# A change to a kernel

A Trainium2 kernel in raw Bass. Each change is traced through the code before it is run; then its result is given, and at the end why.

## The inputs

From the reference program:

~~~python
D_MODEL = 1024
BATCH = 1
SEQ = 256
DEPTH = 1
N_HEADS = 16
N_KV_GROUPS = 4
HEADS_PER_GROUP = N_HEADS // N_KV_GROUPS
D_QK = 96
D_V = 64
CMP_BLOCK = 32
CMP_STRIDE = 16
CMP_HIDDEN = 256
SLC_BLOCK = 64
SLC_TOPN = 16
SLC_QUERY_BLOCK = 64
WINDOW = 512
WIN_QUERY_BLOCK = 128
ATTN_SCALE = D_QK ** -0.5
FORCE_BONUS = 1e6
N_BUCKETS = 32
MAX_DISTANCE = 128
CONV_CHANNELS = D_MODEL
CONV_WIDTH = 31
PEER_HEADS = 8
PEER_NKEYS = 128
PEER_EXPERTS = PEER_NKEYS * PEER_NKEYS
PEER_DQ = 256
PEER_TOPK = 16
PEER_TOKEN_BLOCK = 128
Q_COLS = N_HEADS * D_QK
K_COLS = N_KV_GROUPS * D_QK
V_COLS = N_KV_GROUPS * D_V
NSA_GATE_COLS = 3 * N_HEADS
GLU_COLS = 2 * CONV_CHANNELS
MERGE_COLS = 2 * D_MODEL
IN_SPLITS = (Q_COLS, K_COLS, K_COLS, K_COLS, V_COLS, V_COLS, V_COLS, NSA_GATE_COLS, GLU_COLS, MERGE_COLS)
IN_COLS = sum(IN_SPLITS)
NORM_EPS = 1e-6
NEG_INF = -1e30
kernel_name = 'hybrid_nsa_conformer_peer_block'
~~~

The reference program's inputs, by name, type and shape:

~~~text
x: float32 [1, 256, 1024]
c: float32 [1, 1024]
w_ada: float32 [1, 1024, 6144]
b_ada: float32 [1, 6144]
g_pre_mix: float32 [1, 1024]
g_post_mix: float32 [1, 1024]
g_pre_ffn: float32 [1, 1024]
g_post_ffn: float32 [1, 1024]
rel_table: float32 [32, 16]
w_in: float32 [1, 1024, 7600]
cmp_w1k: float32 [1, 3072, 256]
cmp_w2k: float32 [1, 256, 96]
cmp_pos_k: float32 [1, 32, 96]
cmp_w1v: float32 [1, 2048, 256]
cmp_w2v: float32 [1, 256, 64]
cmp_pos_v: float32 [1, 32, 64]
w_attn_out: float32 [1, 1024, 1024]
conv_w: float32 [1, 31, 1, 1024]
conv_b: float32 [1, 1024]
conv_ln_g: float32 [1, 1024]
conv_ln_b: float32 [1, 1024]
w_conv_out: float32 [1, 1024, 1024]
w_out: float32 [1, 1024, 1024]
peer_wq: float32 [1, 1024, 2048]
peer_subkeys: float32 [1, 8, 2, 128, 128]
peer_u: float32 [1, 16384, 1024]
peer_v: float32 [1, 16384, 1024]
~~~

## The kernel

This version passes the check below. Parts that the changes do not touch are left out, as marked.

~~~python
from contextlib import ExitStack
import numpy as np
import concourse.bass as bass
from concourse import mybir
F32 = mybir.dt.float32
F32R = mybir.dt.float32r
I32 = mybir.dt.int32
U32 = mybir.dt.uint32
ALU = mybir.AluOpType
ACT = mybir.ActivationFunctionType
AX = mybir.AxisListType.X
P = 128
D = 1024
DT = D // P
SEQ = 256
TT = SEQ // P
HEADS = 16
GROUPS = 4
REP = HEADS // GROUPS
DQK = 96
DV = 64
CMP_L = 32
CMP_ST = 16
NCMP = SEQ // CMP_ST - 1
NBLK = SEQ // CMP_ST
NFAR = (P - CMP_L) // CMP_ST + 1
NCG = GROUPS * NBLK - 1
HID = 256
SCALE = DQK ** -0.5
BUCKETS = 32
MAXDIST = 128
TAPS = 31
PADT = TAPS - 1
PH = 8
NK = 128
TOPK = 16
NE = PH * TOPK
REV = 2 * SEQ - 1
EPS = 1e-6
NEG = -1e30
RING = 4
SPLITS = 2
ROUND = 8
CH = 8
CPT = NE // CH
HU = 1
SEG = HU * TOPK // CH
UNITS = TT * CPT // SEG
T_GLU, T_MERGE, T_GROUP, T_V, T_CO, T_AO, T_OUT, T_WQ, TILES = 0, 16, 32, 64, 72, 80, 88, 96, 112
EARLY = 4
T_PLAIN = T_WQ + EARLY
T_REV, T_W1 = 28, 64
M_CHUNK0 = 12
C_BADA, C_GPM, C_GOM, C_GPF, C_GOF, C_CB, C_LG, C_LB, C_CW = 0, 48, 56, 64, 72, 80, 88, 96, 104
NCOLS = C_CW + TAPS * DT
VHALF = (2 * GROUPS * DV + 3 * HEADS) // 2
class Chain:
    def __init__(self, eng, sem):
        self.eng, self.sem, self.n, self.k = eng, sem, 0, 0
    def add(self, ins):
        ins.then_inc(self.sem, 1)
        self.k += 1
        return self.n + self.k
    def link(self, ins):
        self.eng.wait_ge(self.sem, self.add(ins))
    def enter(self, i, per):
        self.base, self.per = self.n + self.k, per
        self.n, self.k = self.base + i * per, 0
    def leave(self, times):
        assert self.k == self.per, self.k
        self.n, self.k = self.base + self.per * times, 0
def build(nc, a, out):
    ctx = ExitStack()
    with ctx:
        def sb(name, shape, dt=F32):
            return ctx.enter_context(nc.sbuf_tensor(name, shape, dt))
        def sem(name):
            return ctx.enter_context(nc.semaphore(name))
        arena = sb("arena", [P, 16, D])
        ring = arena[:, 0:RING, :]
        front = arena[:, 4:8, :].rearrange("p a b -> p (a b)")
        upad_ = front[:, 0:DT * (PADT + SEQ)]
        vcf = front[:, DT * (PADT + SEQ):DT * (PADT + SEQ) + GROUPS * SEQ]
        vcT = vcf.rearrange("p (g t) -> p g t", g=GROUPS)
        adaw = arena[:, 8:16, :]
        adaw0 = arena[:, 0:8, :]
        w1 = arena[:, 8:16, :].rearrange("p a b -> p (a b)").rearrange("p (l n) -> p l n", n=HID)
        early = arena[:, 12:16, :]
        urow = arena[:, 8:16, :]
        x = sb("x", [P, TT, D])
        whi = sb("whi", [P, SPLITS, D], F32R)
        wlo = sb("wlo", [P, SPLITS, D], F32R)
        xhi = sb("xhi", [P, DT, SEQ], F32R)
        xlo = sb("xlo", [P, DT, SEQ], F32R)
        qT = sb("qT", [P, HEADS, SEQ])
        kT_ = sb("kT", [P, GROUPS * 3 * SEQ])
        kT = kT_[:, :].rearrange("p (g b t) -> p g b t", g=GROUPS, b=3)
        subk = kT_[:, 0:2 * PH * NK].rearrange("p (m k) -> p m k", k=NK)
        V = sb("V", [P, TT, 2 * GROUPS * DV])
        gates = sb("gates", [P, TT, 3, HEADS])
        upad = upad_.rearrange("p (j t) -> p j t", j=DT)
        y = sb("y", [P, DT, SEQ])
        yf = y[:, :, :].rearrange("p a b -> p (a b)")
        swork = yf[:, 0:512].rearrange("p (m k) -> p m k", k=NK)
        cand = yf[:, 512:1024].rearrange("p (h c) -> p h c", h=2)
        cwork = yf[:, 1024:1536].rearrange("p (h c) -> p h c", h=2)
        oneh = yf[:, 1536:1536 + 2 * TOPK * TOPK].rearrange("p (u e c) -> p u e c", u=2, c=TOPK)
        sig = sb("sig", [P, 2 * DT, SEQ])
        h2 = sig[:, 0:8, :].rearrange("p a b -> p (a b)").rearrange("p (t d) -> p t d", t=TT)
        tb = arena[:, 8:12, :].rearrange("p a b -> p (a b)").rearrange("p (h t) -> p h t", h=HEADS)
        qf = qT[:, :, :].rearrange("p a b -> p (a b)")
        rows = [qf[:, v * D:(v + 1) * D] for v in range(3)] + [V[:, :, :].rearrange("p a b -> p (a b)")]
        query = qT[:, 0:4, :]
        h2T = qT[:, 4:12, :]
        sc = sb("sc", [P, 4096])
        xs = sc[:, 0:2048].rearrange("p (t d) -> p t d", t=TT)
        ohr = sc[0:BUCKETS + 1, 2048:2560]
        cact = sc[:, 3072:4096]
        kcA, kcB, vcAB = (sc[:, 1024 * i:1024 * i + 1024] for i in range(3))
        attn = xs
        ssb = sc[:, :].rearrange("p (t m k) -> p t m k", t=TT, k=NK)
        S_ = sb("S", [P, 2 * 2 * SEQ])
        S = S_[:, :].rearrange("p (u b t) -> p u b t", u=2, b=2)
        revsb = S_[0:HEADS, 0:512]
        wide = S_[:, :].rearrange("p (j t) -> p j t", j=DT)
        junk = sc[:, 0:1024]
        PT = sb("PT", [P, 2, 512])
        tmp = PT[:, :, :].rearrange("p a b -> p (a b)")
        scaled = [tmp, sc[:, 1024:2048]]
        PcT = sb("PcT", [P, 512])
        htok = PcT[0:NCG, :].rearrange("p (u n) -> p u n", u=2)
        vrows = [arena[:, s, :] for s in range(4, 8)] + [S_[:, :], tmp, kT_[:, 2 * PH * NK:2 * PH * NK + D],
                                                         qf[:, 12 * SEQ:16 * SEQ]]
        cols = sb("cols", [P, NCOLS])
        mod = sb("mod", [P, 48])
        modst = sb("modst", [P, 8])
        A1 = sb("A1", [P, DT])
        vec4 = sb("vec4", [P, 4, DT])
        table = sb("table", [BUCKETS + 1, HEADS])
        posk = sb("posk", [P, CMP_L])
        posv = sb("posv", [P, CMP_ST])
        w2k = sb("w2k", [P, 2, DQK])
        w2v = sb("w2v", [P, 2, DV])
        hidk = sb("hidk", [P, 2, 64])
        hidv = sb("hidv", [P, 2, 64])
        kcT = sb("kcT", [DQK, NCG])
        vcv = sb("vcv", [NCMP, GROUPS * DV])
        tbc = sb("tbc", [P, TT, HEADS, NCMP])
        Sc = sb("Sc", [P, REP, NCMP])
        nmc = sb("nmc", [P, REP])
        nm = sb("nm", [P, 2, 2])
        Z = sb("Z", [P, 2, REP, 3])
        rz = sb("rz", [P, REP, 3])
        coef = sb("coef", [P, REP, 3])
        otmp = sb("otmp", [P, 2, 2 * 3 * DV])
        ident = sb("ident", [P, P])
        ones = sb("ones", [P, P])
        iota16 = sb("iota16", [P, TOPK])
        rowok = sb("rowok", [P, 1])
        eps = sb("eps", [P, 1])
        ss = sb("ss", [P, 8])
        std = sb("std", [P, 8])
        rstd = sb("rstd", [P, 8])
        stdc = sb("stdc", [P, SEQ])
        EU = SEG * CH
        v16 = sb("v16", [P, 2 * HU, TOPK])
        i16 = sb("i16", [P, 2 * HU, TOPK], U32)
        i16f = sb("i16f", [P, 2 * HU, TOPK])
        t16 = sb("t16", [P, HU, TOPK])
        p16 = sb("p16", [P, EU], U32)
        pa = sb("pa", [P, 2, TOPK], U32)
        paf = sb("paf", [P, 2, TOPK])
        e12 = sb("e12", [P, 2, TOPK])
        idx = sb("idx", [P, TT * CPT, CH], I32)
        wgt = sb("wgt", [P, TT * CPT, CH])
        wsum = sb("wsum", [P, HU])
        stage = sb("stage", [P, SEG, CH], I32)
        dot = sb("dot", [P, 2, CH])
        gl = sb("gl", [P, 2, CH])
        cf = sb("cf", [P, 2, CH])
        diag = sig[:, 8:16, :].rearrange("p a b -> p (a b)").rearrange("p (u s c) -> p u s c", u=2, s=CH)
        pb = ctx.enter_context(nc.psum_tensor("pb", [P, 8, 512], F32))
        s_x, s_c, s_cols, s_tbl, s_oh, s_small = (sem(n) for n in
                                                  ("x_in", "c_in", "cols_in", "table_in", "onehot_in", "small_in"))
        ring_in = [sem(f"ring_in{i}") for i in range(RING)]
        ada_in1 = [sem(f"ada_in1_{i}") for i in range(8)]
        ada_in = [sem(f"ada_in{i}") for i in range(8)]
        ada_more = [sem(f"ada_more{i}") for i in range(8)]
        rev_out, tb_in, w1_in, sub_in = sem("rev_out"), sem("tb_in"), sem("w1_in"), sem("sub_in")
        ring_used, ada_used = sem("ring_used"), sem("ada_used")
        w_hi, w_lo, x_hi, x_lo = sem("w_hi"), sem("w_lo"), sem("x_hi"), sem("x_lo")
        v_sc = sem("v_sc")
        early_in = [sem(f"early_in{i}") for i in range(EARLY)]
        g_const, g_rowok, g_chain = sem("g_const"), sem("g_rowok"), sem("g_chain")
        a_c, a_ss, a_std, a_rev = (sem(n) for n in ("a_c", "a_ss", "a_std", "a_rev"))
        a_evac, a_v, a_gk, a_hk, a_kc, a_gv, a_hv, a_vc, a_stdc, a_z = (
            sem(n) for n in ("a_evac", "a_v", "a_gk", "a_hk", "a_kc", "a_gv", "a_hv", "a_vc", "a_stdc", "a_z"))
        p_tk, p_tv, w1v_in = sem("p_tk"), sem("p_tv"), sem("w1v_in")
        a_cexp, a_exp, a_pt, a_pct, a_row, a_h2T, a_q, a_wexp = (
            sem(n) for n in ("a_cexp", "a_exp", "a_pt", "a_pct", "a_row", "a_h2T", "a_q", "a_wexp"))
        a_s = sem("a_s")
        a_turn, a_gl, a_dg = sem("a_turn"), sem("a_gl"), sem("a_dg")
        p_rev, p_xT, p_mean, p_var, p_hk, p_kc, p_hv, p_vc = (
            sem(n) for n in ("p_rev", "p_xT", "p_mean", "p_var", "p_hk", "p_kc",
                             "p_hv", "p_vc"))
        p_cs, p_s, p_t, p_ct, p_o, p_at, p_row, p_h2T, p_sc = (
            sem(n) for n in ("p_cs", "p_s", "p_t", "p_ct", "p_o", "p_at", "p_row", "p_h2T",
                             "p_sc"))
        v_chain, v_xs, v_hT, v_y, v_pos, v_sq, v_yn, v_zb = (
            sem(n) for n in ("v_chain", "v_xs", "v_hT", "v_y", "v_pos", "v_sq", "v_yn", "v_zb"))
        v_cs, v_csub, v_st, v_mx, v_coef, v_o, v_at, v_m, v_row, v_x2, v_h2 = (
            sem(n) for n in ("v_cs", "v_csub", "v_st", "v_mx", "v_coef", "v_o", "v_at", "v_m", "v_row", "v_x2",
                             "v_h2"))
        v_idx, v_wsub, v_cf, v_out = sem("v_idx"), sem("v_wsub"), sem("v_cf"), sem("v_out")
        u_in = [sem(f"u_in{i}") for i in range(CH)]
        v_in = [sem(f"v_in{i}") for i in range(CH)]
        u_free, v_free, g_staged, g_turn = sem("u_free"), sem("v_free"), sem("g_staged"), sem("g_turn")
        o_done = sem("o_done")
        rev_dram = nc.dram_tensor("rev_scratch", (HEADS, P, REV), F32).ap()
        def group_of(gi):
            return divmod(gi, GROUPS)
        def unit_keys(n):
            tt, g = group_of(n // REP)
            return tt, g * REP + n % REP, g, n % REP, P * (tt + 1)
        NU = TT * HEADS
        block = ctx.enter_context(nc.Block())
        @block.sync
        def _(sp):
            sp.dma_start(cact, a["c"].partition_broadcast(P)).then_inc(s_c, 16)
            sp.dma_start(cols[:, :], a["cols"]).then_inc(s_cols, 16)
            sp.dma_start(x[:, :, :], a["x"].rearrange("(t p) d -> p t d", p=P)).then_inc(s_x, 16)
            for s in range(8):
                sp.dma_start(adaw0[:, s, :], a["w_ada"][s]).then_inc(ada_in[s], 16)
            for s in range(8):
                sp.dma_start(adaw[:, s, :], a["w_ada"][8 + s]).then_inc(ada_in1[s], 16)
            sp.dma_start(table[0:BUCKETS, :], a["rel_table"]).then_inc(s_tbl, 16)
            for s in range(RING):
                sp.wait_ge(ada_used, s + 1)
                sp.dma_start(ring[:, s, :], a["w_stream"][s]).then_inc(ring_in[s], 16)
            sp.dma_start(ohr, a["onehot_rev"]).then_inc(s_oh, 16)
            sp.dma_start(posk[:, :], a["pos_k"]).then_inc(s_small, 16)
            sp.dma_start(posv[:, :], a["pos_v"]).then_inc(s_small, 16)
            sp.dma_start(w2k[:, :, :], a["w2k"]).then_inc(s_small, 16)
            sp.dma_start(w2v[:, :, :], a["w2v"]).then_inc(s_small, 16)
            def load(r, s):
                sp.wait_ge(w_lo, (r - 1) * RING + s + 1)
                sp.dma_start(ring[:, s, :], a["w_stream"][r * RING + s]).then_inc(ring_in[s], 16)
            def load_rounds(first, last):
                with sp.Fori(first, last) as r:
                    for s in range(RING):
                        load(r, s)
            load_rounds(1, T_REV // RING)
            sp.wait_ge(a_rev, 1)
            for i in range(8):
                load(T_REV // RING + i // RING, i % RING)
                hs = slice(2 * i, 2 * i + 2)
                sp.dma_start(rev_dram[hs], revsb[hs, 0:REV].unsqueeze(1).broadcast_to((2, P, REV))
                             ).then_inc(rev_out, 16)
            load_rounds(T_REV // RING + 2, T_W1 // RING)
            for tile in range(T_W1, T_W1 + 12):
                load(tile // RING, tile % RING)
                i = tile - T_W1 - 2
                if i == 0:
                    sp.wait_ge(ada_used, 48)
                if 0 <= i < 8:
                    ls = slice(i * CMP_L // 8, (i + 1) * CMP_L // 8)
                    sp.dma_start(w1[:, ls, :], a["w1k"][:, ls, :]).then_inc(w1_in, 16)
            load_rounds(T_W1 // RING + 3, T_AO // RING + 1)
            sp.wait_ge(p_hk, 2)
            for m in range(EARLY):
                sp.dma_start(early[:, m, :], a["w_stream"][T_WQ + m]).then_inc(early_in[m], 16)
            load_rounds(T_AO // RING + 1, T_WQ // RING)
            for s in range(RING):
                sp.wait_ge(w_lo, T_WQ - RING + s + 1)
                sp.dma_start(ring[:, s, :], a["w_stream"][T_PLAIN + s]).then_inc(ring_in[s], 16)
            with sp.Fori(T_PLAIN // RING + 1, TILES // RING) as r:
                for s in range(RING):
                    sp.wait_ge(ring_used, (r - 1) * RING + s + 1)
                    sp.dma_start(ring[:, s, :], a["w_stream"][r * RING + s]).then_inc(ring_in[s], 16)
            for t in range(TT):
                sp.wait_ge(v_out, t + 1)
                sp.dma_start(out[t * P:(t + 1) * P, :], x[:, t, :]).then_inc(o_done, 16)
            sp.wait_ge(o_done, 16 * TT)
        @block.gpsimd
        def _(g):
            g_ch = Chain(g, g_chain)
            g_ch.link(nc.gpsimd.memset(table[BUCKETS:BUCKETS + 1, :], NEG))
            nc.gpsimd.memset(eps[:, :], EPS).then_inc(g_const, 1)
            nc.gpsimd.memset(ones[:, :], 1.0 / D).then_inc(g_const, 1)
            g_ch.link(nc.gpsimd.memset(ident[:, :], 0.0))
            nc.gpsimd.affine_select(out=ident[:, :], in_=ident[:, :], compare_op=ALU.not_equal, fill=1.0, base=0,
                                    pattern=[[-1, P]], channel_multiplier=1).then_inc(g_const, 1)
            nc.gpsimd.iota(iota16[:, :], pattern=[[1, TOPK]], base=0, channel_multiplier=0,
                           allow_small_or_imprecise_dtypes=True).then_inc(g_const, 1)
            nc.gpsimd.memset(tbc[:, 0, :, NFAR:NCMP], NEG).then_inc(g_rowok, 1)
            g_ch.link(nc.gpsimd.memset(rowok[:, :], 1.0))
            nc.gpsimd.affine_select(out=rowok[:, :], in_=rowok[:, :], compare_op=ALU.is_ge, fill=0.0,
                                    base=-(CMP_L - 1), pattern=[[0, 1]], channel_multiplier=1).then_inc(g_rowok, 1)
            def split_lo(slot, tile, n=D, src=ring):
                g.wait_ge(w_hi, tile + 1)
                g.sem_inc(g_turn, 1)
                nc.gpsimd.tensor_tensor(wlo[:, slot % SPLITS, 0:n], src[:, slot % RING, 0:n],
                                        whi[:, slot % SPLITS, 0:n].bitcast(F32), ALU.subtract).then_inc(w_lo, 1)
            def split_rounds(first, last, n=D):
                with g.Fori(first, last) as r:
                    for s in range(ROUND):
                        split_lo(s, r * ROUND + s, n)
            split_rounds(0, T_V // ROUND)
            split_rounds(T_V // ROUND, T_CO // ROUND, 2 * VHALF)
            for s in range(SPLITS):
                split_lo(s, T_CO + s)
            g.wait_ge(p_hk, 1)
            g.dma_start(w1[:, 0:CMP_ST, :], a["w1v"]).then_inc(w1v_in, 16)
            g.wait_ge(rev_out, 128)
            g.wait_ge(p_hv, 1)
            g.dma_start(tb, bass.AP(rev_dram.tensor, P - 1, [[REV - 1, P], [P * REV, HEADS], [1, SEQ]])
                        ).then_inc(tb_in, 16)
            for s in range(SPLITS, ROUND):
                split_lo(s, T_CO + s)
            for s in range(SPLITS):
                split_lo(s, T_AO + s)
            g.wait_ge(p_s, NU)
            g.dma_start(subk, a["subkeys"]).then_inc(sub_in, 16)
            for s in range(SPLITS, ROUND):
                split_lo(s, T_AO + s)
            split_rounds(T_OUT // ROUND, T_WQ // ROUND)
            for m in range(EARLY):
                split_lo(m, T_WQ + m, src=early)
            g.wait_ge(v_st, NU)
            g.wait_ge(v_m, DT)
            with g.Fori(0, UNITS) as k:
                g.wait_ge(v_idx, k + 1)
                g.sem_inc(g_turn, 1)
                for b in range(SEG):
                    c = k * SEG + b
                    nc.gpsimd.tensor_copy(stage[:, b, :], idx[:, c, :]).then_inc(g_staged, 1)
                    g.wait_ge(g_staged, c + 1)
                    g.sem_inc(g_turn, 1)
                    for s in range(CH):
                        g.wait_ge(u_free, c * CH + (s + 1))
                        g.sem_inc(g_turn, 1)
                        nc.gpsimd.indirect_dma_start(
                            out=urow[:, s, :], out_offset=None, in_=a["peer_u"],
                            in_offset=bass.IndirectOffsetOnAxis(ap=stage[:, b, s:s + 1], axis=0),
                        ).then_inc(u_in[s], 16)
                    for s in range(CH):
                        g.wait_ge(v_free, c * CH + (s + 1))
                        g.sem_inc(g_turn, 1)
                        nc.gpsimd.indirect_dma_start(
                            out=vrows[s], out_offset=None, in_=a["peer_v"],
                            in_offset=bass.IndirectOffsetOnAxis(ap=stage[:, b, s:s + 1], axis=0),
                        ).then_inc(v_in[s], 16)
        @block.tensor
        def _(pe):
            mm = nc.tensor.matmul
            pe.sem_inc(v_free, CH)
            pe.wait_ge(g_const, 4)
            pe.wait_ge(v_xs, TT)
            for j in range(DT):
                for t in range(TT):
                    o = (j % 2) * SEQ + t * P
                    last = nc.tensor.transpose(pb[:, 4 + j // 2, o:o + P], xs[:, t, j * P:(j + 1) * P], ident[:, :])
                if j % 2:
                    last.then_inc(p_xT, 1)
            def column_tile(bank, slot, tile, ready=None):
                w = slot % SPLITS
                pe.wait_ge(w_hi, tile + 1)
                for k in range(DT):
                    if ready is not None:
                        pe.wait_ge(x_hi, ready + k + 1)
                    mm(pb[:, bank, 0:SEQ], whi[:, w, k * P:(k + 1) * P], xhi[:, k, :], start=(k == 0), stop=False)
                for k in range(DT):
                    if ready is not None:
                        pe.wait_ge(x_lo, ready + k + 1)
                    mm(pb[:, bank, 0:SEQ], whi[:, w, k * P:(k + 1) * P], xlo[:, k, :], start=False, stop=False)
                pe.wait_ge(w_lo, tile + 1)
                for k in range(DT):
                    last = mm(pb[:, bank, 0:SEQ], wlo[:, w, k * P:(k + 1) * P], xhi[:, k, :],
                              start=False, stop=(k == DT - 1))
                last.then_inc(ring_used, 1)
            def column_round(r, first=False):
                for s in range(ROUND):
                    if not first or s >= 4:
                        pe.wait_ge(a_evac, r * ROUND + (s - 3))
                    column_tile(s % 4, s, r * ROUND + s, ready=0 if first and s == 0 else None)
            column_round(0, first=True)
            pe.wait_ge(s_tbl, 16)
            pe.wait_ge(s_oh, 16)
            mm(pb[0:HEADS, 4, :], table[:, :], ohr, start=True, stop=True).then_inc(p_rev, 1)
            column_round(1)
            with pe.Fori(T_MERGE // ROUND, T_V // ROUND) as r:
                column_round(r)
            def token_tile(k, tile, banks, width):
                w = k % SPLITS
                pe.wait_ge(w_hi, tile + 1)
                for xp, wp in ((xhi, whi), (xlo, whi), (xhi, wlo)):
                    if wp is wlo:
                        pe.wait_ge(w_lo, tile + 1)
                    for t in range(TT):
                        for hf in range(2):
                            last = mm(pb[:, banks[t] + hf, 0:width], xp[:, k, t * P:(t + 1) * P],
                                      wp[:, w, hf * width:(hf + 1) * width],
                                      start=(k == 0 and xp is xhi and wp is whi), stop=(k == DT - 1 and wp is wlo))
                last.then_inc(ring_used, 1)
            pe.wait_ge(a_evac, T_V)
            for k in range(DT):
                token_tile(k, T_V + k, (0, 2), VHALF)
            pe.wait_ge(v_y, 2)
            for k in range(DT):
                last = mm(pb[:, 4, 0:SEQ], ones[:, :], y[:, k, :], start=(k == 0), stop=(k == DT - 1))
            last.then_inc(p_mean, 1)
            pe.wait_ge(w1_in, 128)
            pe.wait_ge(v_pos, 4)
            for l in range(CMP_L):
                src = kcA if l < CMP_ST else kcB
                last = mm(pb[0:NCG, 5, 0:HID], src[:, l:l + (NCG - 1) * CMP_ST + 1:CMP_ST], w1[:, l, :],
                          start=(l == 0), stop=(l == CMP_L - 1))
                if l == CMP_ST - 1:
                    last.then_inc(p_hk, 1)
            last.then_inc(p_hk, 1)
            pe.wait_ge(v_sq, 1)
            for k in range(DT):
                last = mm(pb[:, 4, SEQ:2 * SEQ], ones[:, :], upad[:, k, 0:SEQ], start=(k == 0), stop=(k == DT - 1))
            last.then_inc(p_var, 1)
            def hidden_transposed(u, bank):
                for hh in range(2):
                    last = nc.tensor.transpose(pb[:, bank, hh * 64:hh * 64 + NCG], htok[:, u, hh * P:(hh + 1) * P],
                                               ident[0:NCG, 0:NCG])
                return last
            pe.wait_ge(a_gk, 1)
            hidden_transposed(0, 6).then_inc(p_tk, 1)
            pe.wait_ge(w1v_in, 16)
            for l in range(CMP_ST):
                last = mm(pb[0:NCG, 7, 0:HID], vcAB[:, l:l + (NCG - 1) * CMP_ST + 1:CMP_ST], w1[:, l, :],
                          start=(l == 0), stop=(l == CMP_ST - 1))
            last.then_inc(p_hv, 1)
            pe.wait_ge(a_hk, 1)
            pe.wait_ge(s_small, 64)
            for k in range(2):
                last = mm(pb[0:DQK, 6, 256:256 + NCG], w2k[:, k, :], hidk[:, k, 0:NCG], start=(k == 0), stop=(k == 1))
            last.then_inc(p_kc, 1)
            pe.wait_ge(a_v, 6)
            for j in range(DT):
                if j >= 4:
                    pe.wait_ge(v_zb, j - 3)
                column_tile(j % 4, j, T_CO + j, ready=None if j else DT)
            pe.wait_ge(a_gv, 1)
            hidden_transposed(1, 5).then_inc(p_tv, 1)
            pe.wait_ge(a_hv, 1)
            for g in range(GROUPS):
                for k in range(2):
                    last = mm(pb[0:NCMP, 5, 256 + g * DV:256 + (g + 1) * DV], hidv[:, k, g * NBLK:g * NBLK + NCMP],
                              w2v[:, k, :], start=(k == 0), stop=(k == 1))
            last.then_inc(p_vc, 1)
            pe.wait_ge(a_kc, 1)
            pe.wait_ge(a_vc, 1)
            pe.wait_ge(v_zb, DT)
            pe.wait_ge(a_stdc, 1)
            def cmp_scores(gi):
                tt, g = group_of(gi)
                if gi >= 1:
                    pe.wait_ge(v_cs, gi)
                for hh in range(REP):
                    last = mm(pb[:, 4, hh * NCMP:(hh + 1) * NCMP], qT[0:DQK, g * REP + hh, tt * P:(tt + 1) * P],
                              kcT[:, g * NBLK:g * NBLK + NCMP], start=True, stop=True)
                last.then_inc(p_cs, 1)
            def cmp_transposes(gi):
                pe.wait_ge(a_cexp, gi + 1)
                if gi >= 1:
                    pe.wait_ge(a_pct, gi)
                for hh in range(REP):
                    last = nc.tensor.transpose(pb[0:NCMP, 5, hh * P:(hh + 1) * P], Sc[:, hh, :], ident[:, :])
                last.then_inc(p_ct, 1)
            def scores(n):
                tt, h, g, hh, keys = unit_keys(n)
                if n >= 2:
                    pe.wait_ge(v_st, n - 1)
                mm(pb[:, n % 2, :], qT[:, h, tt * P:(tt + 1) * P], kT[:, g, 1:3, :],
                   start=True, stop=True).then_inc(p_s, 1)
            def transposes(n):
                tt, h, g, hh, keys = unit_keys(n)
                pe.wait_ge(a_exp, 2 * (n + 1))
                if n >= 2:
                    pe.wait_ge(a_pt, n - 1)
                for b in range(2):
                    for kb in range(tt + 1):
                        o = (b * (tt + 1) + kb) * P
                        last = nc.tensor.transpose(pb[:, 2 + n % 2, o:o + P], S[:, n % 2, b, kb * P:(kb + 1) * P],
                                                   ident[:, :])
                last.then_inc(p_t, 1)
            def values(n):
                tt, h, g, hh, keys = unit_keys(n)
                gi = n // REP
                pe.wait_ge(a_pt, n + 1)
                pe.wait_ge(a_pct, gi + 1)
                if gi >= 1 and hh % 2 == 0:
                    pe.wait_ge(v_o, 2 * (gi - 1) + hh // 2 + 1)
                o = (hh % 2) * 3 * DV
                bank = 6 + hh // 2
                mm(pb[:, bank, o:o + DV], PcT[0:NCMP, hh * P:(hh + 1) * P], vcv[:, g * DV:(g + 1) * DV],
                   start=True, stop=True)
                for b in range(2):
                    for kb in range(tt + 1):
                        last = mm(pb[:, bank, o + (1 + b) * DV:o + (2 + b) * DV],
                                  PT[:, n % 2, (b * (tt + 1) + kb) * P:(b * (tt + 1) + kb + 1) * P],
                                  V[:, kb, (b * GROUPS + g) * DV:(b * GROUPS + g + 1) * DV],
                                  start=(kb == 0), stop=(kb == tt))
                last.then_inc(p_o, 1)
            for n in range(NU + 2):
                if n < NU:
                    if n % REP == 0:
                        cmp_scores(n // REP)
# ... lines 513 to 535 left out
            def row(v):
                pe.wait_ge(v_row, v + 1)
                if v >= 2:
                    pe.wait_ge(a_row, v - 1)
                for j in range(DT):
                    last = mm(pb[:, 2 + 2 * (v % 2) + j // 4, (j % 4) * P:(j % 4 + 1) * P], wide[:, j, :], ident[:, :],
                              start=True, stop=True)
                last.then_inc(p_row, 1)
# ... lines 544 to 558 left out
            def expert_chunk(t, b, c, first=False):
                for s in range(CH):
                    pe.wait_ge(v_in[s], c * 16 + 16)
                    pe.wait_ge(a_dg, c * CH + (s + 1))
                    for hf in range(2):
                        last = mm(pb[:, 4 + 2 * t + hf, :], diag[:, b, s, :], vrows[s][:, hf * 512:(hf + 1) * 512],
                                  start=(first and s == 0), stop=False, skip_group_check=True)
                    last.then_inc(v_free, 1)
            pe.wait_ge(x_lo, 3 * DT + 8)
            pe.wait_ge(sub_in, 16)
            def subkey_scores(m):
                pe.wait_ge(a_q, m + 1)
                if m >= 2:
                    pe.wait_ge(a_s, m - 1)
                for t in range(TT):
                    last = mm(pb[:, 2 + m % 2, t * NK:(t + 1) * NK], query[:, m % 4, t * P:(t + 1) * P],
                              subk[:, m, :], start=True, stop=True)
                last.then_inc(p_sc, 1)
            for m in range(2 * PH + 1):
                if m == 2:
                    subkey_scores(m - 1)
                if m < 2 * PH:
                    if m >= 2:
                        pe.wait_ge(a_q, m - 1)
                    if T_WQ + m < T_PLAIN:
                        column_tile(m % 2, m, T_WQ + m)
                    else:
                        pe.wait_ge(ring_in[m % RING], 16 * ((T_WQ + m - EARLY) // RING + 1))
                        if T_WQ + m == T_PLAIN:
                            pe.wait_ge(a_h2T, 4)
                        for k in range(DT):
# ... lines 590 to 596 left out
            for t in range(TT):
                for b in range(2):
                    if t or b:
                        expert_chunk(t, b, CPT * t + b, first=(b == 0))
                with pe.Fori(1, CPT // 2) as i:
                    for b in range(2):
                        expert_chunk(t, b, i * 2 + (CPT * t + b))
        @block.scalar
        def _(act):
            fn = nc.scalar.activation
            def turn():
                act.sem_inc(a_turn, 1)
            act.wait_ge(s_c, 16)
            fn(cact, cact, ACT.Silu).then_inc(a_c, 1)
# ... lines 611 to 616 left out
            def evac(tile, s, dst, func):
                act.wait_ge(ring_used, tile + (s + 1))
                turn()
                fn(dst, pb[:, s % 4, 0:SEQ], func).then_inc(a_evac, 1)
            def split_hi(slot, tile, n=D):
                if isinstance(tile, int) and tile >= T_WQ:
                    src = early
                    act.wait_ge(early_in[slot % RING], 16)
                else:
                    src = ring
                    act.wait_ge(ring_in[slot % RING], tile_landed(slot, tile))
                if not isinstance(tile, int) or tile >= SPLITS:
                    act.wait_ge(ring_used, tile + (1 - SPLITS))
                turn()
                fn(whi[:, slot % SPLITS, 0:n], src[:, slot % RING, 0:n], ACT.Copy).then_inc(w_hi, 1)
            def tile_landed(slot, tile):
                return (tile - slot % RING) * (16 // RING) + 16
# ... lines 634 to 638 left out
            def ada_load(i, s):
                act.wait_ge(ada_used, i * 8 + (s - 7))
                turn()
                act.dma_start(adaw[:, s, :], a["w_ada"][i * 8 + s]).then_inc(ada_more[s], 16)
            with act.Fori(0, T_MERGE // ROUND) as r:
                for s in range(ROUND):
                    split_hi(s + SPLITS, r * ROUND + (s + SPLITS))
# ... lines 646 to 651 left out
            fn(revsb, pb[0:HEADS, 4, :], ACT.Copy).then_inc(a_rev, 1)
            with act.Fori(0, (T_GROUP - T_MERGE) // ROUND) as r:
                for s in range(ROUND):
                    split_hi(s + SPLITS, r * ROUND + (s + SPLITS + T_MERGE))
# ... lines 656 to 702 left out
            def exps(n):
                tt, h, g, hh, keys = unit_keys(n)
                gi = n // REP
                act.wait_ge(v_mx, n + 1)
                if gi >= 2 and hh == 0:
                    act.wait_ge(v_coef, 2 * (gi - 1))
                for b in range(2):
                    fn(S[:, n % 2, b, 0:keys], S[:, n % 2, b, 0:keys], ACT.Exp, bias=nm[:, n % 2, b:b + 1],
                       accum_out=Z[:, gi % 2, hh, 1 + b:2 + b]).then_inc(a_exp, 1)
# ... lines 712 to 742 left out
            def row(v):
                act.wait_ge(p_row, v + 1)
                fn(rows[v], pb[:, 2 + 2 * (v % 2):4 + 2 * (v % 2), :].rearrange("p a b -> p (a b)"),
                   ACT.Copy).then_inc(a_row, 1)
            for v in range(2):
                row(v)
            for s in range(ROUND):
                split_hi(s + SPLITS, T_OUT + s + SPLITS)
            act.wait_ge(ring_used, T_WQ)
            act.wait_ge(p_row, 2)
            for t in range(TT):
# ... lines 754 to 774 left out
            def unit_exp(k):
                act.wait_ge(v_wsub, k + 1)
                fn(wgt[:, SEG * k:SEG * (k + 1), :], wgt[:, SEG * k:SEG * (k + 1), :], ACT.Exp).then_inc(a_wexp, 1)
            def coefficients(c, b):
                act.wait_ge(u_free, c * CH + 2 * CH)
                fn(gl[:, b, :], dot[:, b, :], ACT.Gelu_apprx_tanh).then_inc(a_gl, 1)
                act.wait_ge(v_cf, c + 1)
                for s in range(CH):
                    fn(diag[:, b, s, :], ident[:, :], ACT.Copy, scale=cf[:, b, s:s + 1]).then_inc(a_dg, 1)
            def score_out(m):
                act.wait_ge(p_sc, m + 1)
                fn(ssb[:, :, m, :], pb[:, 2 + m % 2, 0:TT * NK].rearrange("p (t k) -> p t k", t=TT),
                   ACT.Copy).then_inc(a_s, 1)
            for m in range(2 * PH + 1):
                if m == 2:
                    score_out(m - 1)
                if m < 2 * PH:
                    if T_WQ + m + SPLITS < T_PLAIN:
                        split_hi(m + SPLITS, T_WQ + m + SPLITS)
                    act.wait_ge(ring_used, T_WQ + m + 1)
                    fn(query[:, m % 4, :], pb[:, m % 2, 0:SEQ], ACT.Copy).then_inc(a_q, 1)
                if m >= 1 and m != 2:
# ... lines 797 to 799 left out
                if m == M_CHUNK0 - 1:
                    coefficients(0, 0)
            for k in range(UNITS):
                for b in range(SEG):
                    if b == 0 and k + 1 < UNITS:
                        unit_exp(k + 1)
                    if k or b:
                        coefficients(SEG * k + b, b)
            for t in range(TT):
                act.wait_ge(v_free, CH + NE * (t + 1))
                fn(junk, pb[:, 4 + 2 * t:6 + 2 * t, :].rearrange("p a b -> p (a b)"), ACT.Square,
                   accum_out=ss[:, 6 + t:7 + t]).then_inc(a_ss, 1)
# ... lines 812 to 814 left out
        def _(dve):
            V_ = nc.vector
            ch = Chain(dve, v_chain)
            dve.sem_inc(u_free, CH)
            def ada_part(i, landed, n, w=adaw):
                for s in range(8):
                    dve.wait_ge(landed[s], n * 16 + 16)
                    V_.tensor_tensor_reduce(out=w[:, s, :], in0=w[:, s, :], in1=cact, scale=1.0, scalar=0.0,
                                            op0=ALU.mult, op1=ALU.add, accum_out=modst[:, s:s + 1]
                                            ).then_inc(ada_used, 1)
                dve.wait_ge(ada_used, i * 8 + 8)
                ch.link(V_.tensor_tensor(mod[:, bass.ds(i * 8, 8)], modst[:, :], cols[:, bass.ds(i * 8 + C_BADA, 8)], ALU.add))
            dve.wait_ge(a_c, 1)
            dve.wait_ge(s_cols, 16)
# ... lines 829 to 831 left out
            for t in range(TT):
                V_.tensor_scalar(xs[:, t, :], x[:, t, :], rstd[:, t:t + 1], None, ALU.mult).then_inc(v_xs, 1)
            ada_part(1, ada_in1, 0)
            def split_x(j, n):
                dve.wait_ge(x_hi, n + 1)
                V_.tensor_tensor(xlo[:, j, :], y[:, j, :], xhi[:, j, :].bitcast(F32), ALU.subtract).then_inc(x_lo, 1)
# ... lines 838 to 848 left out
            ada_part(2, ada_more, 0)
            with dve.Fori(0, 2) as r:
                ch.enter(r, 4 * TAPS + 4 - 4 + 1)
                for jj in range(4):
# ... lines 853 to 857 left out
                for k in range(TAPS):
                    for jj in range(4):
                        j = r * 4 + jj
                        w = cols[:, bass.ds(j * TAPS + (C_CW + k), 1)]
                        if k == 0:
                            ins = V_.tensor_scalar(y[:, j, :], upad[:, j, 0:SEQ], w, cols[:, bass.ds(j + C_CB, 1)],
                                                   ALU.mult, ALU.add)
                        else:
# ... lines 866 to 884 left out
            def blocks(v):
                return v.rearrange("p (c l) -> p c l", l=CMP_ST)
# ... lines 887 to 908 left out
            dve.wait_ge(g_rowok, 2)
            ch.add(V_.tensor_scalar(gates[:, 0, 0, :], gates[:, 0, 0, :], rowok[:, :], None, ALU.mult))
            for j in range(DT):
                dve.wait_ge(ring_used, T_CO + j + 1)
# ... lines 913 to 932 left out
            def logits(n):
                tt, h, g, hh, keys = unit_keys(n)
                dve.wait_ge(p_s, n + 1)
                if n >= 2:
                    dve.wait_ge(p_t, n - 1)
                V_.scalar_tensor_tensor(out=S[:, n % 2, :, 0:keys],
                                        in0=pb[:, n % 2, :].rearrange("p (b t) -> p b t", b=2)[:, :, 0:keys],
                                        scalar=SCALE,
                                        in1=tb[:, h, SEQ - keys:SEQ].unsqueeze(1).broadcast_to((P, 2, keys)),
                                        op0=ALU.mult, op1=ALU.add).then_inc(v_st, 1)
                dve.wait_ge(v_st, n + 1)
                V_.tensor_reduce(nm[:, n % 2, :], S[:, n % 2, :, 0:keys], AX, ALU.max, negate=True).then_inc(v_mx, 1)
# ... lines 945 to 978 left out
            def row(v):
                if v:
                    dve.wait_ge(p_row, v)
                else:
                    dve.wait_ge(p_t, NU)
                V_.tensor_copy(wide, vec4[:, v, :].unsqueeze(2).broadcast_to((P, DT, P))).then_inc(v_row, 1)
            for t in range(TT):
                for jj in range(2):
                    dve.wait_ge(x_hi, 2 * DT + 2 * t + jj + 1)
                    part = (slice(None), slice(4 * jj, 4 * jj + 4), slice(t * P, (t + 1) * P))
                    V_.tensor_tensor(xlo[part], pb[:, 2 + 2 * t + jj, :].rearrange("p (j t) -> p j t", j=4),
                                     xhi[part].bitcast(F32), ALU.subtract).then_inc(x_lo, 1)
# ... lines 991 to 1000 left out
            for v in range(2, 4):
                row(v)
            dve.wait_ge(ring_used, T_WQ)
            dve.wait_ge(a_row, 1)
            for t in (1, 0):
# ... lines 1006 to 1044 left out
            def retrieve(k):
                t, q = divmod(k, CPT // SEG)
                dve.wait_ge(a_s, 2 * HU * (q + 1))
                top16(2 * HU, lambda m: ssb[:, t, 2 * HU * q + m, :], lambda m: swork[:, m, :],
# ... lines 1049 to 1065 left out
                ch.link(V_.tensor_reduce(e12[:, :, :], oneh, AX, ALU.add))
                V_.scalar_tensor_tensor(out=idx[:, SEG * k:SEG * (k + 1), :].rearrange("p a b -> p (a b)"),
                                        in0=e12[:, 0, :], scalar=float(NK), in1=e12[:, 1, :],
                                        op0=ALU.mult, op1=ALU.add).then_inc(v_idx, 1)
                V_.tensor_tensor(weights(k), t16[:, :, :], t16[:, :, 0:1].broadcast_to((P, HU, TOPK)),
                                 ALU.subtract).then_inc(v_wsub, 1)
                dve.wait_ge(v_wsub, k + 1)
            def weights(k):
                return wgt[:, SEG * k:SEG * (k + 1), :].rearrange("p a b -> p (a b)").rearrange(
                    "p (h k) -> p h k", h=HU)
            def softmax_sum(k):
                w = weights(k)
                dve.wait_ge(a_wexp, k + 1)
                ch.link(V_.tensor_reduce(wsum[:, :], w, AX, ALU.add))
                ch.link(V_.reciprocal(wsum[:, :], wsum[:, :]))
                ch.link(V_.tensor_tensor(w, w, wsum[:, :].unsqueeze(2).broadcast_to((P, HU, TOPK)), ALU.mult))
            dve.wait_ge(g_const, 4)
            retrieve(0)
            for k in range(UNITS):
                t = k * SEG // CPT
                if k + 1 < UNITS:
                    retrieve(k + 1)
                for b in range(SEG):
                    c = SEG * k + b
                    for s in range(CH):
                        dve.wait_ge(u_in[s], c * 16 + 16)
                        V_.tensor_tensor_reduce(out=urow[:, s, :], in0=urow[:, s, :], in1=h2[:, t, :], scale=1.0,
                                                scalar=0.0, op0=ALU.mult, op1=ALU.add,
                                                accum_out=dot[:, b, s:s + 1]).then_inc(u_free, 1)
                    if b == 0:
                        softmax_sum(k)
# ... lines 1097 to 1107 left out
def bucket(dist):
    exact = BUCKETS // 2
    nf = np.maximum(dist, 1).astype(np.float32)
    big = exact + (np.log(nf / np.float32(exact)) / np.float32(np.log(MAXDIST / exact)) * np.float32(BUCKETS - exact)).astype(np.int32)
    b = np.where(dist < exact, dist, np.minimum(big, BUCKETS - 1))
    return np.where(dist < 0, BUCKETS, b)
def onehot(dist):
    return (bucket(dist)[None] == np.arange(BUCKETS + 1).reshape((-1,) + (1,) * dist.ndim)).astype(np.float32)
def column_tiles(w, width):
    n = w.shape[1] // width
    t = np.zeros((n, P, DT, P), w.dtype)
    t[:, :, :, 0:width] = w.reshape(DT, P, n, width).transpose(2, 1, 0, 3)
    return t.reshape(n, P, D)
def rows128(v):
    return np.concatenate([v, np.zeros((P - v.shape[0],) + v.shape[1:], v.dtype)], axis=0)
def kernel(**inputs):
    import concourse.bacc as _bacc
    from concourse.bass_utils import run_bass_kernel_spmd as _run
    f = {n: np.ascontiguousarray(v) for n, v in inputs.items()}
    w_in = f["w_in"][0]
# ... lines 1128 to 1130 left out
    vc2 = np.tile(vc.reshape(D, GROUPS, 1, DV), (1, 1, 2, 1)).reshape(D, GROUPS * P)
# ... lines 1132 to 1142 left out
    def col(v):
        return v.reshape(-1, P).T
    cols = np.concatenate([col(f[n][0]) for n in ("b_ada", "g_pre_mix", "g_post_mix", "g_pre_ffn", "g_post_ffn",
                                                  "conv_b", "conv_ln_g", "conv_ln_b")]
                          + [f["conv_w"][0, :, 0, :].reshape(TAPS, DT, P).transpose(2, 1, 0).reshape(P, -1)], axis=1)
    j = np.arange(512)
    arrays = {
        "x": f["x"][0], "c": f["c"][0],
        "w_ada": f["w_ada"][0].T.reshape(48, P, D),
        "w_stream": np.concatenate(stream, axis=0),
        "cols": cols,
        "rel_table": f["rel_table"],
# ... lines 1155 to 1161 left out
        "subkeys": f["peer_subkeys"][0].reshape(2 * PH, NK, P).transpose(2, 0, 1),
        "peer_u": f["peer_u"][0], "peer_v": f["peer_v"][0],
    }
    nc = _bacc.Bacc("TRN2", target_bir_lowering=False, num_devices=1)
    feed, aps = {}, {}
    for name, v in arrays.items():
        v = np.ascontiguousarray(v)
        feed[f"in_{name}"] = v
        aps[name] = nc.dram_tensor(f"in_{name}", v.shape, mybir.dt.from_np(v.dtype), kind="ExternalInput").ap()
    o = nc.dram_tensor("out_y", (SEQ, D), F32, kind="ExternalOutput").ap()
# ... lines 1172 to 1175 left out
~~~

## The check

Each version is built for the chip and then run in the instruction-level simulator with its race detector on. The run must end, and the outputs must be finite and agree with the reference within bounds. A version can fail by a data race, a semaphore race, a deadlock, NaN or inf, wrong values, a read of memory that it has not written, or a refusal by the build. The simulator fills memory that was never written with NaN and refuses most reads of bytes that still belong to an earlier tile. The race detector takes semaphore waits and drains, with what follows from them, as order. Queue order serves between TensorE's matmuls and transposes, except in the row-tile case below; on another engine it does not order a compute instruction's write after an earlier compute instruction's read, whatever the distance. It also counts as data races, when nothing orders them, two engines on one PSUM bank and 32-partition quadrant, reads included; two matmuls from different row tiles of one tiling mode into one bank and quadrant; and two Pool instructions in which different Q7 cores both read or both write the same 16 partitions, the cores being counted from each operand's start partition. A wait on an engine's compute instruction covers its earlier compute instructions. Most reads of SBUF or PSUM bytes last written under another tensor's name are refused, padding included.

## Change 1, to the kernel above

~~~diff
--- before.py
+++ after.py
@@ -174,7 +174,6 @@
         idx = sb("idx", [P, TT * CPT, CH], I32)
         wgt = sb("wgt", [P, TT * CPT, CH])
         wsum = sb("wsum", [P, HU])
-        stage = sb("stage", [P, SEG, CH], I32)
         dot = sb("dot", [P, 2, CH])
         gl = sb("gl", [P, 2, CH])
         cf = sb("cf", [P, 2, CH])
@@ -214,7 +213,7 @@
         v_idx, v_wsub, v_cf, v_out = sem("v_idx"), sem("v_wsub"), sem("v_cf"), sem("v_out")
         u_in = [sem(f"u_in{i}") for i in range(CH)]
         v_in = [sem(f"v_in{i}") for i in range(CH)]
-        u_free, v_free, g_staged, g_turn = sem("u_free"), sem("v_free"), sem("g_staged"), sem("g_turn")
+        u_free, v_free, g_turn = sem("u_free"), sem("v_free"), sem("g_turn")
         o_done = sem("o_done")
         rev_dram = nc.dram_tensor("rev_scratch", (HEADS, P, REV), F32).ap()
         def group_of(gi):
@@ -328,28 +327,22 @@
                 split_lo(m, T_WQ + m, src=early)
             g.wait_ge(v_st, NU)
             g.wait_ge(v_m, DT)
-            with g.Fori(0, UNITS) as k:
-                g.wait_ge(v_idx, k + 1)
-                g.sem_inc(g_turn, 1)
-                for b in range(SEG):
-                    c = k * SEG + b
-                    nc.gpsimd.tensor_copy(stage[:, b, :], idx[:, c, :]).then_inc(g_staged, 1)
-                    g.wait_ge(g_staged, c + 1)
-                    g.sem_inc(g_turn, 1)
-                    for s in range(CH):
-                        g.wait_ge(u_free, c * CH + (s + 1))
-                        g.sem_inc(g_turn, 1)
-                        nc.gpsimd.indirect_dma_start(
-                            out=urow[:, s, :], out_offset=None, in_=a["peer_u"],
-                            in_offset=bass.IndirectOffsetOnAxis(ap=stage[:, b, s:s + 1], axis=0),
-                        ).then_inc(u_in[s], 16)
-                    for s in range(CH):
-                        g.wait_ge(v_free, c * CH + (s + 1))
-                        g.sem_inc(g_turn, 1)
-                        nc.gpsimd.indirect_dma_start(
-                            out=vrows[s], out_offset=None, in_=a["peer_v"],
-                            in_offset=bass.IndirectOffsetOnAxis(ap=stage[:, b, s:s + 1], axis=0),
-                        ).then_inc(v_in[s], 16)
+            g.wait_ge(w_lo, T_WQ + EARLY)
+            for c in range(TT * CPT):
+                if c % SEG == 0:
+                    g.wait_ge(v_idx, c // SEG + 1)
+                for e in range(CH):
+                    g.wait_ge(u_free, c * CH + (e + 1))
+                    nc.gpsimd.indirect_dma_start(
+                        out=urow[:, e, :], out_offset=None, in_=a["peer_u"],
+                        in_offset=bass.IndirectOffsetOnAxis(ap=idx[:, c, e:e + 1], axis=0),
+                    ).then_inc(u_in[e], 16)
+                for e in range(CH):
+                    g.wait_ge(v_free, c * CH + (e + 1))
+                    nc.gpsimd.indirect_dma_start(
+                        out=vrows[e], out_offset=None, in_=a["peer_v"],
+                        in_offset=bass.IndirectOffsetOnAxis(ap=idx[:, c, e:e + 1], axis=0),
+                    ).then_inc(v_in[e], 16)
         @block.tensor
         def _(pe):
             mm = nc.tensor.matmul
~~~

### Trace

1. The diff, hunk by hunk.
- Hunk 1 removes the SBUF tensor `stage`, `[P, SEG, CH]` I32, which is 2 × 8 × 4 = 64 bytes a partition.
- Hunk 2 removes the semaphore `g_staged`; `g_turn` remains, because `split_lo` still increments it.
- Hunk 3 adds `g.wait_ge(w_lo, T_WQ + EARLY)` on Pool. It replaces the hardware loop `Fori(0, UNITS)` by a Python loop over `TT * CPT` chunks, drops the `tensor_copy` into `stage` with its `g_staged` wait and the `g_turn` increments, and takes the gather offsets from `idx[:, c, e:e + 1]`. It touches `idx`, `urow`, `vrows`, `v_idx`, `u_free`, `v_free`, `u_in`, `v_in` and `w_lo`.

2. Constants. NE = 8 × 16 = 128, CH = 8, CPT = 16, SEG = 1 × 16 // 8 = 2, UNITS = 2 × 16 // 2 = 16. The old loop ran 16 units of 2 chunks, c = 0..31. The new one runs `range(32)`, c = 0..31. Each chunk issues 8 gathers from `peer_u` and 8 from `peer_v` in the same order as before, 512 in all.

3. Can the new wait be met? The increments of `w_lo` are those in `split_lo`. `split_rounds(0, 8)` gives 64, `split_rounds(8, 9)` gives 8, the `T_CO` pieces give 2 + 6, the `T_AO` pieces give 2 + 6, and `split_rounds(11, 12)` gives 8, so 96. The `early` loop adds 4: 100. The wait asks for `T_WQ + EARLY` = 96 + 4 = 100. All of these come before the wait on the same queue, and the last of them waits for `w_hi` 100, which the old program also needed. The value is reached exactly and no cycle is added.

4. What did the removed `g_staged` wait protect besides `stage`? `urow` is `arena[:, 8:16, :]`, and `early` is `arena[:, 12:16, :]`. The last four `split_lo` instructions read `early` slots 0..3, which are `urow` slots 4..7. A gather into `urow[:, 4, :]` at c = 0 therefore overwrites bytes that Pool has been reading. The Trainium skill's GPSIMD engine page says that a Pool instruction's completion holds nothing back unless something waits on its semaphore, so queue position would not suffice. The old wait on the copy covered these earlier Pool reads. In the new text `w_lo` >= 100 does it directly, since each subtraction increments `w_lo` on completion and 100 is the total.

5. ScalarE also reads `early`, in `split_hi` with `src = early`, which ends in `.then_inc(w_hi, 1)`. Pool's `split_lo` for tile 99 has `g.wait_ge(w_hi, tile + 1)`, which is 100, ahead of the gathers. The loads that filled `early` were awaited by ScalarE through `early_in` before those reads. So both writers and readers of arena slots 12..15 precede the gathers.

6. Other old contents under the destinations. `tb` lies in arena 8:12 and is read by `logits`, whose in-order `v_st` increments Pool awaits with `g.wait_ge(v_st, NU)`. `vrows` overlay arena 4:8, `S_`, `tmp`, a part of `kT_` and the end of `qf`. The waits on `v_st`, `v_m` and `p_s` are kept unchanged, and `v_idx` >= 1 still precedes the first gather. The removed copy waited on nothing further than Pool's own work, so no edge from another engine goes away with it.

7. Does a gather read `idx` before it is written? The writer is VectorE in `retrieve(k)`: `out=idx[:, SEG * k:SEG * (k + 1), :]` with `.then_inc(v_idx, 1)`, all 128 partitions.
- c = 0: `0 % 2 == 0`, so wait `v_idx` >= 1, which means `retrieve(0)` wrote chunks 0 and 1.
- c = 1: no new wait; the one at c = 0 covers it.
- c = 16: wait for 16 // 2 + 1 = 9, and `retrieve(8)` writes chunks 16 and 17.
- c = 30: wait for 16; `retrieve(15)` writes chunks 30 and 31. VectorE calls `retrieve(k + 1)` only for `k + 1 < UNITS`, so 16 increments exist.

8. Might a later write change the offsets while a queued gather still reads them? Dropping the staging buffer makes this a fair worry, because a DMA may fetch its operands late. `idx` has shape `[P, 32, 8]`, however, and unit k writes only its own 16 elements, once. `retrieve(k + 1)` touches disjoint bytes. The hazard that `stage` had, reuse of `stage[:, b, :]` one unit later, disappears with the buffer.

9. Counts on the destination slots. VectorE starts with `dve.sem_inc(u_free, CH)`, and PE with `pe.sem_inc(v_free, CH)`.
- c = 0, e = 0..7: waits 1..8 are met by those initial 8.
- c = 1, e = 0: `u_free` >= 9 needs the first dot of chunk 0, which has used slot 0; `v_free` >= 9 needs PE's matmuls on `vrows[0]` for chunk 0.
- c = 31, e = 7: 31 × 8 + 8 = 256, reached after chunk 30's last slot (8 + 31 × 8 = 256).
These are the old numbers. Slot e's semaphore has one gather in flight: the next is issued only after its consumer waited for `u_in[e]` or `v_in[e]` at `c * 16 + 16`. After the last chunk each reads 32 × 16 = 512. No wait can be met by another gather's increments.

10. Deadlock question: Pool for chunk c waits for slots freed by chunk c − 1. The dots of chunk c − 1 wait for its own `u_in`; PE's part needs `v_in` and `a_dg` of chunk c − 1, whose gathers are already issued. `retrieve(k + 1)` is called before unit k's dots, and `retrieve(1)` depends on scores, not on gathers. At c = 2, `v_idx` >= 2 is therefore reachable while chunks 0 and 1 are under way. The order of issue is the old one.

11. Operands. `idx[:, c, e:e + 1]` is `[P, 1]`, I32, in SBUF, with a static offset, the same form as `stage[:, b, s:s + 1]`; only the row pitch differs, 256 × 4 bytes instead of 16 × 4. Partitions still come from dim 0. Indirect DMA on the Pool queue is what the DMA page of the Trainium skill requires. The new name `e` collides with nothing in the Pool function.

12. The dropped `g_turn` increments: no printed line waits on `g_turn`. Static waits directly in front of a Pool DMA appear already, as `g.wait_ge(rev_out, 128)` and `g.wait_ge(p_hv, 1)` before the `tb` load. The unprinted parts of `retrieve` and `top16` do not alter the printed `v_idx` line. SBUF use shrinks.

13. Weighing: no fault was found. The riskiest new access is the first set of gathers into `urow` slots 4..7, over bytes that Pool's last subtractions read; `g.wait_ge(w_lo, T_WQ + EARLY)` closes it. The direct read of `idx` is closed by `g.wait_ge(v_idx, c // SEG + 1)` and by each chunk of `idx` being written once. The forecast is that the version passes, with the small remaining doubt on the build of 512 unrolled gathers.

Verdict before the run: it passes the check (chance of passing: 91 in 100).

### Result

The version passed the check. It also gave the right result on a Trainium2 chip.

## Why change 1 passed

A near version failed with a data race:

~~~text
RaceCondition: Single-core race (core 0)
WRITE(arena) without proper synchronization with prior op READ(arena) which is Pool instruction #116, but this WRITE is only synchronized with Pool instructions through #115. The current op is SDMA packets on SWDGE queue 0 (qPoolDynamic) engines 0,1,2,3,4,5,6,7,8,9,10,11,12,13,14,15 (#9 on engine 0).
Prior Instruction I-606 :  PL TensorTensor out=[dt.float32r@wlo_set:[[2048, 128], [1, 1024]]] in=[dt.float32@arena_set+14336:[[16384, 128], [1, 1024]], dt.float32@whi_set:[[2048, 128], [1, 1024]]] op=AluOpType.subtract  update:S[w_lo]++1
[cut]
~~~

From that version to this one:

~~~diff
--- before.py
+++ after.py
@@ -328,4 +328,5 @@
             g.wait_ge(v_st, NU)
             g.wait_ge(v_m, DT)
+            g.wait_ge(w_lo, T_WQ + EARLY)
             for c in range(TT * CPT):
                 if c % SEG == 0:
~~~

The weak place is the overlap of `urow`, `arena[:, 8:16, :]`, with `early`, `arena[:, 12:16, :]`. Pool's last four subtractions, tiles 96 to 99, read `early` slots 0 to 3. The first gathers then write `urow` slots 4 to 7, the same bytes.

In the earlier kernel the `tensor_copy` into `stage` and `g.wait_ge(g_staged, c + 1)` stood between them. A wait on a Pool compute instruction covers the earlier compute instructions, so that pair ordered these reads too. Both are gone here, and `g.wait_ge(w_lo, T_WQ + EARLY)` takes their place: 96 + 4 = 100, the full count of subtractions.

The near version lacks only that line. Its message pairs a gather's write with a `TensorTensor` read at `arena_set+14336`, and 14336 / 1024 is slot 14: `early` slot 2, tile 98, `urow` slot 6. It stood synchronized only through the Pool instruction before. Likely cause: `v_idx` 1 comes after `a_s` 2, hence after tile 97's `pe.wait_ge(w_lo, tile + 1)`, 98, and no further.

The rule comes from the check, which does not let Pool queue order place a write after an earlier read; the GPSIMD page likewise says completion gates only what waits on the semaphore. Offsets are safe: each unit of `idx` is written once, before its `v_idx`.

The trace in hindsight. Step 4 decided it: it found the four `early` reads under `urow` slots 4 to 7, saw that the removed `g_staged` wait had covered them, and closed the gap with `w_lo` at 100. Step 3's recount holds: 64 + 8 + 8 + 8 + 8 + 4 = 100. Steps 2, 9 and 11 recount to 512 gathers, a last wait of 256, and 256 against 16 elements a row. Step 7 did not rest on the left-out parts of `retrieve`, since the `idx` write and its `v_idx` increment are printed. The doubt over building 512 unrolled gathers is settled by the result, and the chip run gave the right output too.

To carry over. When a staging copy and its semaphore wait are removed ahead of Pool-issued DMAs, check which earlier Pool reads that wait also covered, and whether another wait reaches the last of them before a gather overwrites those bytes.
